# A change to a kernel

A Trainium2 kernel in Tile. Each change is traced through the code before it is run; then its result is given, and at the end why.

## The inputs

From the reference program:

~~~python
D_MODEL = 1024
BATCH = 1
SEQ = 512
DEPTH = 1
DEC_BATCH = 1
DEC_SEQ = 64
PAST_LEN = 512
CHUNK = 64
GM_CHUNK = 128
GM_GROUPS = 4
GM_WIDTH = D_MODEL // 2
GM_HEAD = GM_WIDTH // GM_GROUPS
GLA_HEADS = 4
GLA_KDIM = D_MODEL // 2
GLA_VDIM = D_MODEL
GLA_DK = GLA_KDIM // GLA_HEADS
GLA_DV = GLA_VDIM // GLA_HEADS
GLA_RANK = 16
GLA_TEMP = 16.0
D_FF = 2816
IN_COLS = 2 * GM_WIDTH + 2 * GLA_KDIM + 2 * GLA_VDIM + GLA_RANK + 2 * D_MODEL
ALPHA = (2.0 * DEPTH) ** 0.25
BETA = (8.0 * DEPTH) ** -0.25
EPS = 1e-5
kernel_name = "gmlp_gla_gated_parallel_deepnorm_macaron_stream"
_first_inputs = setup_inputs
_narrow_inputs = setup_inputs
~~~

The reference program's inputs, by name, type and shape:

~~~text
x_prompt: float32 [1, 512, 1024]
x_sample: float32 [1, 64, 1024]
state_gla: float32 [1, 1, 4, 128, 256]
ln_g: float32 [1, 3, 1024]
ln_b: float32 [1, 3, 1024]
ffn_w1: float32 [1, 2, 1024, 2816]
ffn_w3: float32 [1, 2, 1024, 2816]
ffn_w2: float32 [1, 2, 2816, 1024]
w_in: float32 [1, 1024, 6160]
gm_ln_g: float32 [1, 512]
gm_ln_b: float32 [1, 512]
gm_ws: float32 [1, 4, 128, 128]
gm_bs: float32 [1, 4, 128]
gla_wa2: float32 [1, 16, 512]
gla_ba: float32 [1, 512]
gla_norm_g: float32 [1, 256]
w_pa: float32 [1, 512, 1024]
w_pb: float32 [1, 1024, 1024]
w_o: float32 [1, 1024, 1024]
~~~

## The kernel

This version passes the check below. Parts that the changes do not touch are left out, as marked.

~~~python
from collections import deque
from contextlib import ExitStack
import numpy as np
import concourse.bass as bass
import concourse.tile as tile
from concourse import mybir
from concourse.masks import make_identity
F32 = mybir.dt.float32
F32R = mybir.dt.float32r
I32 = mybir.dt.int32
AF = mybir.ActivationFunctionType
ALU = mybir.AluOpType
PSUM = bass.MemoryType.PSUM
P = 128
D = 1024
KD = D // P
SEQ = 512
DEC = 64
NT = SEQ + DEC
NH = (256, 320)
OFF = (0, 256)
TILES = [(0, 128), (1, 128), (2, 128), (3, 128), (4, 64)]
FF = 2816
ALPHA = 2.0 ** 0.25
EPS = 1e-5
HEADS = 4
LNEXP = "natural_log_exp_and_others"
RANK = 16
C_U, C_ZV, C_Q, C_K, C_V, C_GG, C_GLR, C_GA, C_GB = 0, 512, 1024, 1536, 2048, 3072, 4096, 4112, 5136
FGROUPS = (
    [list(range(0, 4)), list(range(4, 10)), list(range(10, 16)), list(range(16, 22))],
    [list(range(0, 4)), list(range(4, 10)), list(range(10, 16)), list(range(16, 22))],
)
NPLAIN = (4, 4)
HT = NT // 2
KP = KD // 2
UB = 4
UW = UB * P
N_UNITS = 402
UNITS_FFN = 132
RING = 10
NEXT = 9
NSTG = 5
NSG = 6
LOADS = (("A11", (0,)), ("S1", (1, 2)), ("A12", (3,)), ("S3", (0, 1)), ("A22", (2,)))
NEARLY = 5
FIRST_QK = True
RATES = (2, 2)
DSTEP = (8, 4)
YM = (1, 2)
YV = (2, 3)
DMA_NS = 4500.0
def unit_plan():
    def ffn(j):
        plan = []
        for gi, fs in enumerate(FGROUPS[j]):
            npl = NPLAIN[j] if gi == 0 else 0
            plan += ["p"] * (4 * npl)
            plan += list("acdb") * (len(fs) - npl)
            plan += ["p"] * (KD * len(fs) // UB)
        return plan
    rest = N_UNITS - 2 * UNITS_FFN
    return ffn(0) + ["p"] * rest + ffn(1)
def prep_order(plan):
    out, u, old = [], 0, None
    while u < len(plan):
        if plan[u] == "p":
            if old is not None:
                out += [("P4", old), ("P3", old)]
                old = None
            out.append(("p", u))
            u += 1
            continue
        last = u + UB >= len(plan) or plan[u + UB] == "p"
        out += [("P1", u), ("P5", u)]
        if old is not None:
            out.append(("P4", old))
        out.append(("P6", u))
        if old is not None:
            out.append(("P3", old))
        out += [("P7", u), ("P2", u)] if last else [("P2", u), ("P7", u)]
        old = u
        u += UB
    assert old is None
    return out
PLAN = unit_plan()
ORDER = prep_order(PLAN)
def trunk(tc, xt, wst, par, gmr, wst_gm, wa2e, s0, y, sp, ss, gv):
# ... lines 89 to 91 left out
    def pool(name, bufs=1, **kw):
        return ctx.enter_context(tc.tile_pool(name=name, bufs=bufs, **kw))
    const = pool("const")
    main = pool("main")
    stg = pool("stg", bufs=NSTG)
    r0 = pool("r0", bufs=RING)
    tmp = pool("tmp")
    psm = pool("psm", bufs=5, space=PSUM)
    psg = pool("psg", bufs=3, space=PSUM)
    phase = ExitStack()
    def mm(out, lhsT, rhs, start, stop, **kw):
        c = 1 if rhs.dtype == F32R else 4
        st["t"] += 13.0 + c * rhs.shape[-1] / 2.4
        nc.tensor.matmul(out, lhsT=lhsT, rhs=rhs, start=start, stop=stop, **kw)
    def bank():
        return psg.tile([P, 512], F32, tag="g", name="gps")
    def act(out, in_, func, **kw):
        nc.scalar.activation(out=out, in_=in_, func=func, **kw)
    def tt(out, a, b, op):
        nc.vector.tensor_tensor(out=out, in0=a, in1=b, op=op)
    def stt(out, a, s, b, op0, op1):
        nc.vector.scalar_tensor_tensor(out=out, in0=a, scalar=s, in1=b, op0=op0, op1=op1)
    ident = const.tile([P, P], F32, tag="ident", name="ident")
    tri = const.tile([P, P], F32, tag="tri", name="tri")
    ones = const.tile([P, P], F32, tag="ones", name="ones")
    attb = const.tile([P, NT], F32, tag="attb", name="attb")
    prm = const.tile([P, 50], F32, tag="prm", name="prm")
    cst = const.tile([P, 4], F32, tag="cst", name="cst")
    b_one, b_eps, b_eps4 = cst[:, 0:1], cst[:, 1:2], cst[:, 2:3]
    def ln_g(i, d):
        return prm[:, i * 16 + d:i * 16 + d + 1]
    def ln_b(i, d):
        return prm[:, i * 16 + 8 + d:i * 16 + 8 + d + 1]
    AX = main.tile([P, KD, NT], F32, tag="A", name="A")
    A = [AX[:, :, OFF[h]:OFF[h] + NH[h]] for h in range(2)]
    PADB = 64
    XH = main.tile([P, KD * NT + PADB], F32R, tag="XH", name="XH")
    XL = main.tile([P, KD * NT + PADB], F32R, tag="XL", name="XL")
    def xs(h, k):
        c = k * NT + OFF[h]
        return XH[:, c:c + NH[h]], XL[:, c:c + NH[h]]
    def xq(k, e):
        c = k * NT + e * HT
        return XH[:, c:c + HT], XL[:, c:c + HT]
    sideq = deque()
    def step(n=1):
        for _ in range(n):
            while sideq:
                try:
                    next(sideq[0])
                    break
                except StopIteration:
                    sideq.popleft()
    def drain():
        while sideq:
            step()
    late = []
    def tick():
        now, late[:] = late[:], []
        for f in now:
            f()
    def flush():
        while late:
            tick()
    st = {"dma": 0, "prep": 0, "free": RING, "stg": NSTG, "sg": NSG, "part": 0, "sp": None, "ext": {}, "ext_end": 0, "rate": 2, "t": 0.0, "pick": min, "combined": False}
    early = {"pool": None}
    staged, slots, units, refs, taken, homes = {}, {}, {}, {}, {}, {}
    def dma_unit():
        u = st["dma"]
        if u >= N_UNITS:
            return False
        if early["pool"] is not None and u >= NSTG:
            t = early["pool"].tile([P, UW], F32, tag="G", name="stg", bufs=6)
            kind = None
        elif PLAN[u] == "a":
            what, us = LOADS[st["part"]]
            kind = "stg" if what in ("A11", "A22") else "sg"
            if st[kind] == 0:
                return False
            st[kind] -= 1
            if kind == "stg":
                t = stg.tile([P, UW], F32, tag="stg", name="stg")
            else:
                t = st["sp"].tile([P, UW], F32, tag="sg", name="sg", bufs=NSG)
            nc.sync.dma_start(out=t, in_=wst[u + us[0]])
            for i in us[1:]:
                nc.gpsimd.dma_start(out=t, in_=wst[u + i], accum_op=ALU.add)
            staged[what, u] = (t, st["t"] + DMA_NS * (len(us) - 1), kind)
            st["part"] += 1
            if st["part"] == len(LOADS):
                st["part"] = 0
                st["dma"] += UB
            return True
        else:
            if st["stg"] == 0:
# ... lines 187 to 189 left out
            t = stg.tile([P, UW], F32, tag="stg", name="stg")
        nc.sync.dma_start(out=t, in_=wst[u])
        staged["p", u] = (t, st["t"], kind)
        st["dma"] += 1
        return True
    def unstage(what, u):
        kind = staged.pop((what, u))[2]
        if kind is not None:
            st[kind] += 1
        while dma_unit():
            pass
    READS = {"p": ("p",), "P1": ("A11",), "P5": ("S1",), "P6": ("S1", "A11"), "P2": ("A12",), "P7": ("S3",),
             "P4": ("A22",), "P3": ("A12",)}
    def ready():
        if st["prep"] >= len(ORDER):
            return False
        part, u = ORDER[st["prep"]]
        if st["free"] == 0 and not (part == "p" and u < st["ext_end"] and st["ext"]):
            return False
        return all((i, u) in staged and st["t"] - staged[i, u][1] > DMA_NS for i in READS[part])
    def split(w, u=N_UNITS):
        if u < st["ext_end"] and st["ext"]:
            n = st["pick"](st["ext"])
            t = st["ext"].pop(n)
            homes[u] = (n, t)
        else:
            assert st["free"] > 0
            st["free"] -= 1
            t = r0.tile([P, 2, UW], F32R, tag="u", name="wu")
        act(t[:, 0, :], w, AF.Copy)
        return t
    def low(key, t, w, then=()):
        def f():
            if f in open_low:
                open_low.remove(f)
                tt(t[:, 1, :], w, t[:, 0, :].bitcast(F32), ALU.subtract)
                for g in then:
                    g()
        f.u = key
        open_low.append(f)
        late.append(f)
    open_low = []
    def lows():
        for f in open_low[:]:
            f()
    def prep():
        part, u = ORDER[st["prep"]]
        st["prep"] += 1
        if any((i, u) not in staged for i in READS[part]):
            lows()
        while any((i, u) not in staged for i in READS[part]):
            assert dma_unit(), (part, u)
        w = staged[READS[part][0], u][0]
        if part == "p":
            t = split(w, u)
            then = []
            if UNITS_FFN <= u < UNITS_FFN + KD // UB:
                t4 = t[:, :, :].rearrange("p e (j c) -> p e j c", c=P)
                then.append(lambda: nc.vector.tensor_copy(out=t4[:, 0, :, RANK:2 * RANK], in_=t4[:, 1, :, :RANK]))
            units[u] = t
            low((part, u), t, w, then + [lambda: unstage("p", u)])
            return
        then = []
        if part == "P6":
            lows()
            tt(w, w, staged["A11", u][0], ALU.add)
            unstage("A11", u)
        elif part == "P2":
            s2 = staged["S1", u][0]
            then = [lambda: tt(w, w, s2, ALU.add), lambda: unstage("S1", u)]
        elif part in ("P7", "P4", "P3"):
            then = [lambda: unstage(READS[part][0], u)]
        t = split(w)
        low((part, u), t, w, then)
        slots[part, u] = t
    def take(blocks, uses):
        base = len(specs)
        for s in blocks:
            u = len(specs) // UB
            specs.append(s)
            refs[u] = refs.get(u, 0) + uses
            taken[u] = taken.get(u, 0) + 1
        return list(range(base, len(specs)))
    def wblk(b, width=P):
        u, j = divmod(b, UB)
        while u not in units:
            prep()
        if any(f.u == ("p", u) for f in open_low):
            lows()
        t = units[u]
        return t[:, 0, j * P:j * P + width], t[:, 1, j * P:j * P + width]
    def release(blks):
        for b in blks:
            u = b // UB
            refs[u] -= 1
            if refs[u] == 0 and taken[u] == UB:
                del units[u]
                if u in homes:
                    n, t = homes.pop(u)
                    st["ext"][n] = t
                else:
                    st["free"] += 1
    def pump():
        for _ in range(st["rate"]):
            if ready():
                prep()
    def tgroup(blks, srcs, h, post, ns=1, stacked=False):
        tgroups([(blks, post)], srcs, h, 0, ns, stacked)
    def tgroups(some, srcs, h, tail, ns=1, stacked=False):
        last = len(srcs) - 1
        banks = []
        for _ in some:
            step(ns)
            banks.append(psm.tile([P, 512], F32, tag="mm", name="mps")[:, :NH[h]])
        for js in (range(last + 1 - tail), range(last + 1 - tail, last + 1)):
            for ps, (blks, _) in zip(banks, some):
                for j in js:
                    (xh, xl), (wh, wl) = srcs[j], wblk(blks[j])
                    mm(ps, wh, xh, j == 0, False, skip_group_check=tail > 0)
                    mm(ps, wh, xl, False, stacked and j == last, skip_group_check=tail > 0)
                    if not stacked:
                        mm(ps, wl, xh, False, j == last, skip_group_check=tail > 0)
        tick()
        for ps, (blks, post) in zip(banks, some):
            post(ps)
            release(blks)
            pump()
    def cols(name, c0, ks=range(KD), ncol=P):
        return [(name, k, c0, ncol) for k in ks]
    def xall(h):
        return [xs(h, k) for k in range(KD)]
    TERMS = {"P1": ("x", 0, 0), "P2": ("x", 1, 0), "P3": ("x", 1, 1), "P5": ("t", 0), "P6": ("t", 1),
             "P7": ("t", 2), "P4": ("t", 3)}
    def terms_task(tm):
        q = AX[:, :, :].rearrange("p (k e) n -> p e k n", e=2)
        b11, b12, b21, b22 = [[q[:, e, 2 * c:2 * c + 2, z * HT:(z + 1) * HT] for c in range(2)]
                              for e in range(2) for z in range(2)]
        t1 = [tmp.tile([P, 2, HT], F32, tag=f"t{c}", name="tf") for c in range(2)]
        t2 = [tmp.tile([P, 2, HT], F32, tag=f"t{2 + c}", name="tf") for c in range(2)]
        w = 2 * KP * HT
        def total(o, a, b, second):
            for c in range(2):
                if second:
                    stt(o[c], a[c], -1.0, b[c], ALU.mult, ALU.subtract)
                else:
                    tt(o[c], a[c], b[c], ALU.subtract)
        def parts(i, o):
            while any(n * 2 * UW < (i + 1) * w and (n + 1) * 2 * UW > i * w for n, _ in homes.values()):
                yield
            for c in range(2):
                act(tm[:, i, 0, 2 * c:2 * c + 2, :], o[c], AF.Copy)
            yield
            for c in range(2):
                tt(tm[:, i, 1, 2 * c:2 * c + 2, :], o[c], tm[:, i, 0, 2 * c:2 * c + 2, :].bitcast(F32), ALU.subtract)
        total(t1, b11, b12, False)
        total(t2, t1, b22, True)
        yield
        yield from parts(0, t1)
        total(t1, b22, b12, False)
        yield
        yield from parts(1, t2)
        total(t2, t2, b21, True)
        st["combined"] = True
        yield
        yield from parts(2, t1)
        yield from parts(3, t2)
    def run_sets(sets, tm):
        def product(su, part, ps, start, copy=None):
            step()
            while (part, su) not in slots:
                prep()
            if any(f.u == (part, su) for f in open_low):
                lows()
            t = slots.pop((part, su))
            what = TERMS[part]
            for kp in range(KP):
                c = kp * P
                wh, wl = t[:, 0, c:c + P], t[:, 1, c:c + P]
                if what[0] == "x":
                    xh, xl = xq(2 * kp + what[1], what[2])
                else:
                    xh, xl = tm[:, what[1], 0, kp, :], tm[:, what[1], 1, kp, :]
                mm(ps, wh, xh, start and kp == 0, False, skip_group_check=True)
                mm(ps, wh, xl, False, False, skip_group_check=True)
                mm(ps, wl, xh, False, kp == KP - 1, skip_group_check=True)
            if copy:
                copy = snap(ps, copy)
            tick()
            pump()
            late.append(freed)
            return copy
        def freed():
            st["free"] += 1
        def qbank():
            return psm.tile([P, 512], F32, tag="mm", name="mps")[:, :HT]
        def snap(ps, tag):
            t = (st["sp"] if tag[1] == "2" else tmp).tile([P, HT], F32, tag=tag, name="snap")
            act(t, ps, AF.Copy)
            return t
        old = None
        def p4(o):
            product(o["u"], "P4", o["X"], False)
            late.append(lambda: o["sink"](1, 0, o["X"]))
        def merge(o, i, e, s, ps):
            def f():
                tt(s, s, ps, ALU.add)
                o["sink"](i, e, s)
            late.append(f)
        def p3(o):
            product(o["u"], "P3", o["W"], False)
            merge(o, 0, 1, o["s2"], o["W"])
        for n, (blocks, sink) in enumerate(sets):
            u = len(specs) // UB
            assert len(specs) % UB == 0 and "".join(PLAN[u:u + UB]) == "acdb"
            for part in blocks:
                assert len(part) == UB
                specs.extend(part)
            o = {"u": u, "sink": sink}
            o["X"] = qbank()
            o["s1"] = product(u, "P1", o["X"], True, "s22")
            o["W"] = qbank()
            product(u, "P5", o["W"], True)
            if old:
                p4(old)
            o["s2"] = product(u, "P6", o["X"], False, f"s2{n % 2}")
            if old:
                p3(old)
            def p2(o):
                y = qbank()
                product(o["u"], "P2", y, True)
                merge(o, 0, 0, o["s1"], y)
            def p7(o):
                merge(o, 1, 1, product(o["u"], "P7", o["X"], False, "s11"), o["W"])
            for f in (p7, p2) if n == len(sets) - 1 else (p2, p7):
                f(o)
            old = o
        p4(old)
        p3(old)
        tick()
    def quarters(name, m):
        return [[(name, 2 * kp + j, (m + i) * P, P) for kp in range(KP)]
                for i, j in ((0, 0), (1, 0), (1, 1), (0, 1))]
    def ln_task(i, h, s1, eps_ap, eps, final):
        n = NH[h]
        for _ in range(1 if final else YM[h]):
            yield
        early_tab = i != 1 or h == 0
        last = final and h == 0
        if early_tab and not last:
            nc.scalar.preload_act_table_set(LNEXP)
        mp = bank()[:, :n]
        mm(mp, ones, s1, True, not last)
        if last:
            mm(mp, ones, A[h][:, KD - 1, :], False, True)
            vp = bank()[:, :n]
        sq = []
        for q in range(4):
            a2 = A[h][:, 2 * q:2 * q + 2, :]
            tt(a2, a2, mp.unsqueeze(1).to_broadcast([P, 2, n]), ALU.subtract)
            sq.append(tmp.tile([P, 2, n], F32, tag=f"t{q}", name="lnsq"))
            act(sq[q], a2, AF.Square)
            if last and q < 2:
                for e in range(2):
                    mm(vp, ones, sq[q][:, e, :], q + e == 0, False)
        if last:
            tt(sq[2], sq[2], sq[3], ALU.add)
            for e in range(2):
                mm(vp, ones, sq[2][:, e, :], False, e == 1)
        else:
            for q in (0, 2):
                tt(sq[q], sq[q], sq[q + 1], ALU.add)
            tt(sq[0], sq[0], sq[2], ALU.add)
            tt(sq[0][:, 0, :], sq[0][:, 0, :], sq[0][:, 1, :], ALU.add)
        for _ in range(YV[h]):
            yield
        if not early_tab:
            nc.scalar.preload_act_table_set(LNEXP)
        if not last:
            vp = bank()[:, :n]
            mm(vp, ones, sq[0][:, 0, :], True, True)
        r = tmp.tile([P, n], F32, tag="t1", name="lnr")
        w = tmp.tile([P, n], F32, tag="t2", name="lnw")
        act(r, vp, AF.Ln, bias=eps_ap)
        act(r, r, AF.Exp, scale=-0.5)
        stt(w, vp, eps, r, ALU.add, ALU.mult)
        stt(w, w, -0.5, r, ALU.mult, ALU.mult)
        stt(r, w, 1.5, r, ALU.add, ALU.mult)
        def low(d):
            xh, xl = xs(h, d)
            tt(xl, A[h][:, d, :], xh.bitcast(F32), ALU.subtract)
        dve_d = (3, 5, 7)
        for d0 in range(0, KD, 2):
            a2 = A[h][:, d0:d0 + 2, :]
            tt(a2, a2, r.unsqueeze(1).to_broadcast([P, 2, n]), ALU.mult)
            if d0 and not final:
                low(d0 - 2)
                low(d0 - 1)
            for d in (d0, d0 + 1):
                a = A[h][:, d, :]
                if final and d in (dve_d if last else (1, 3, 5, 7)):
                    nc.vector.tensor_scalar(out=a, in0=a, scalar1=ln_g(i, d), scalar2=ln_b(i, d),
                                            op0=ALU.mult, op1=ALU.add)
                else:
                    act(a, a, AF.Identity, scale=ln_g(i, d), bias=ln_b(i, d))
                if not final:
                    act(xs(h, d)[0], a, AF.Identity)
            if final:
                c0 = KD * OFF[h] + d0 * n
                nc.sync.dma_start(out=y[:, c0:c0 + 2 * n].rearrange("p (d n) -> p d n", n=n), in_=a2)
            ds = 2 if final else DSTEP[h]
            if d0 % ds == ds - 2 and d0 < KD - 2:
                yield
        if not final:
            low(KD - 2)
            low(KD - 1)
        if h == 1:
            st["rate"] = 2
    def tail_end(h):
        st["rate"] = RATES[h]
        if h == 1:
            drain()
    def new_s1(h):
        return tmp.tile([P, NH[h]], F32, tag=f"s1{h}", name="s1")
    def add_s1(s1, h, d, eng=None):
        if d:
            (eng or nc.gpsimd).tensor_tensor(out=s1, in0=A[h][:, 0, :] if d == 1 else s1, in1=A[h][:, d, :], op=ALU.add)
    def open_ext(tiles, end):
        st["ext"], st["ext_end"] = dict(enumerate(tiles)), end
    def open_tm(t, end):
        open_ext([t[:, i * 2 * UW:(i + 1) * 2 * UW].rearrange("p (e c) -> p e c", e=2) for i in range(NEXT)],
                 end)
    def close_ext():
        st["ext_end"] = 0
    def open_ffn(j):
        fp = phase.enter_context(tc.tile_pool(name=f"ffn{j}", bufs=1, reuse_waits="tile"))
        t = fp.tile([P, 4 * 2 * KP * HT], F32R, tag="tm", name="tm")
        open_tm(t, (0, N_UNITS - UNITS_FFN)[j] + 4 * NPLAIN[j])
        st["sp"] = fp
        return fp, t
    def ffn(j, i, fp, tt_):
        G = {}
        tm = tt_[:, :].rearrange("p (i e k n) -> p i e k n", i=4, e=2, k=KP)
        def new_g(f):
            if f not in G:
                G[f] = fp.tile([P, 2, NT], F32R, tag="G", name="G", bufs=6)
        def gate_sets(f):
            sa = {}
            def sink1(i, e, src):
                sa[i, e] = tmp.tile([P, 2, HT], F32, tag=f"t{2 * i + e}", name="sa")
                act(sa[i, e][:, 0, :], src, AF.Silu, scale=(1.0, -1.0)[i])
            def sink3(i, e, src):
                new_g(f + i)
                t = sa[i, e]
                if i:
                    stt(t[:, 1, :], src, -1.0, t[:, 0, :], ALU.mult, ALU.mult)
                else:
                    tt(t[:, 1, :], t[:, 0, :], src, ALU.mult)
                hi = G[f + i][:, 0, e * HT:(e + 1) * HT]
                act(hi, t[:, 1, :], AF.Copy)
                lo = G[f + i][:, 1, e * HT:(e + 1) * HT]
                late.append(lambda: tt(lo, t[:, 1, :], hi.bitcast(F32), ALU.subtract))
            return [(quarters(f"w1_{j}", f), sink1), (quarters(f"w3_{j}", f), sink3)]
        def gate(f, b1, b3, h):
            n, o = NH[h], OFF[h]
            new_g(f)
            s = fp.tile([P, 320], F32, tag="s", name="s", bufs=2)[:, :n]
            g = fp.tile([P, 320], F32, tag="gt", name="gt", bufs=2)[:, :n]
            def post1(ps):
                act(s, ps, AF.Silu)
            def post3(ps):
                tt(g, s, ps, ALU.mult)
                gh = G[f][:, 0, o:o + n]
                gl = G[f][:, 1, o:o + n]
                act(gh, g, AF.Copy)
                late.append(lambda: tt(gl, g, gh.bitcast(F32), ALU.subtract))
            tgroup(b1, xall(h), h, post1)
            tgroup(b3, xall(h), h, post3)
        def gsrc(fs, h):
            n, o = NH[h], OFF[h]
            return [(G[f][:, 0, o:o + n], G[f][:, 1, o:o + n]) for f in fs]
        s1eng = (nc.vector if i == 2 else None, None)
        def acc(gi, d, h, s1=None):
            def post(ps):
                a = A[h][:, d, :]
                if gi == 0:
                    stt(a, a, 2.0 * ALPHA, ps, ALU.mult, ALU.add)
                else:
                    tt(a, a, ps, ALU.add)
                if s1 is not None and not (i == 2 and h == 0 and d == KD - 1):
                    add_s1(s1, h, d, s1eng[h])
            return post
        groups = FGROUPS[j]
        st["combined"] = False
        for gi, fs in enumerate(groups):
            def t13(f):
                return (take(cols(f"w1_{j}", f * P), 2), take(cols(f"w3_{j}", f * P), 2))
            rest = fs
            if gi == 0:
                b13 = [t13(f) for f in fs[:NPLAIN[j]]]
                for h in range(2):
                    if h == 1:
                        drain()
                        close_ext()
                        sideq.append(terms_task(tm))
                    for f, (b1, b3) in zip(fs, b13):
                        gate(f, b1, b3, h)
                while not st["combined"]:
                    step()
                rest = fs[NPLAIN[j]:]
            if rest:
                drain()
                run_sets([q for f in rest[::2] for q in gate_sets(f)], tm)
            if gi == len(groups) - 1:
                open_tm(tt_, (UNITS_FFN, N_UNITS)[j])
            tail = 2 if rest else 1
            if gi < len(groups) - 1:
                bs = [take(cols(f"w2_{j}", d * P, fs), 2) for d in range(KD)]
                for d in range(0, KD, 2):
                    for h in range(2):
                        if d == 0:
                            flush()
                            tgroups([(bs[e], acc(gi, e, h)) for e in range(2)], gsrc(fs, h), h, tail)
                            flush()
                            continue
                        for e in range(2):
                            tgroup(bs[d + e], gsrc(fs, h), h, acc(gi, d + e, h))
                            flush()
            else:
                bs = [take(cols(f"w2_{j}", d * P, fs), 2) for d in range(KD)]
                flush()
                for e, h in enumerate((0, 1) if i == 0 else (1, 0)):
                    s1 = new_s1(h)
                    if e == 0:
                        tgroups([(bs[d], acc(gi, d, h, s1)) for d in range(2)], gsrc(fs, h), h, tail)
                        flush()
                    for d in range(2 - 2 * e, KD):
                        tgroup(bs[d], gsrc(fs, h), h, acc(gi, d, h, s1))
                        flush()
                    tail_end(e)
                    sideq.append(ln_task(i, h, s1, b_eps4, 4 * EPS, i == 2))
            G.clear()
    def rsqrt_newton(out, w, v, add, mul):
        stt(w, v, add, out, ALU.add, ALU.mult)
        stt(w, w, mul, out, ALU.mult, ALU.mult)
        stt(out, w, 1.5, out, ALU.add, ALU.mult)
    def mixer():
        close_ext()
        r1 = ExitStack()
        rp = r1.enter_context(tc.tile_pool(name="r1", bufs=RING, side="right", reuse_waits="tile"))
        open_ext([rp.tile([P, 2, UW], F32R, tag=f"r{i}", name="wu", bufs=1) for i in range(RING)],
                 UNITS_FFN + (18 if FIRST_QK else 14))
        mx = phase.enter_context(tc.tile_pool(name="mx", bufs=1, reuse_waits="tile"))
        lgn = mx.tile([P, 5, 512], F32, tag="T1", name="lgn")
        glr = mx.tile([P, 2, NT], F32, tag="X1", name="glr")
        glrT, wae = glr[0:2 * RANK + 1, 0, :], glr[0:2 * RANK + 1, 1, :512]
        qkv, ggs = {}, {}
        used, done = set(), set()
        def new_qkv(h):
            t = mx.tile([P, 2 * NT + 5 * 256], F32, tag=("T2", "T3")[h % 2], name="qkv")
            qkv[h] = (t[:, 0:NT], t[:, NT:2 * NT], t[:, 2 * NT:].rearrange("p (t c) -> p t c", c=256))
        def post_glr(h):
            def post(ps):
                nc.vector.tensor_copy(out=glrT[0:2 * RANK, OFF[h]:OFF[h] + NH[h]], in_=ps[0:2 * RANK, :])
            return post
        def post_q(hd, h):
            def post(ps):
                act(qkv[hd][0][:, OFF[h]:OFF[h] + NH[h]], ps, AF.Copy, scale=128.0 ** -0.5)
            return post
        def post_k(hd, h):
            def post(ps):
                nc.vector.tensor_copy(out=qkv[hd][1][:, OFF[h]:OFF[h] + NH[h]], in_=ps)
            return post
        def post_gg(hd, m, h):
            def post(ps):
                nc.scalar.copy(ggs[hd][:, m, OFF[h]:OFF[h] + NH[h]], ps)
            return post
        def nat_lhs(T, k):
            c = k * NT + T * P
            return XH[:, c:c + P], XL[:, c:c + P]
        def v_blocks(hd):
            return take([("w_in", k, C_V + hd * 256 + c, P) for k in range(KD) for c in (0, 128)], 5)
        def v_proj(hd, blks, tiles, ns):
            for T, tn in tiles:
                step(ns)
                ps = psm.tile([P, 512], F32, tag="mm", name="mps")[:, :256]
# ... lines 675 to 684 left out
        def proj(c0, post, ns=1):
            b = take(cols("w_in", c0), 2)
            for h in range(2):
                tgroup(b, xall(h), h, post(h), ns)
        def do_gg(hd):
            while hd - 1 not in done:
                step()
            new_gg(hd)
            for m in range(2):
                proj(C_GG + hd * 256 + m * P, lambda h: post_gg(hd, m, h))
        vgd = {}
        def do_zv():
            blks = take([("w_in", k, C_ZV + c * P, P) for k in range(KD) for c in range(4)], 5)
            zps = [psm.tile([P, 512], F32, tag="mm", name="mps") for _ in TILES]
            for q in range(4):
                for T, tn in TILES:
# ... lines 701 to 708 left out
                    if q == 3:
                        if T == 0:
                            vgd["vg"] = mx.tile([P, 5, 512], F32, tag="T1", name="vg")
                        vg = vgd["vg"]
                        if T % 2:
                            nc.vector.tensor_copy(out=vg[:tn, T, :], in_=zps[T][:tn, :])
                        else:
                            nc.scalar.copy(vg[:tn, T, :], zps[T][:tn, :])
                    release(blks[8 * q:8 * q + 8])
                tick()
                pump()
        def lg_task():
            nc.scalar.preload_act_table_set(LNEXP)
            for T, tn in TILES:
                a = bank()[:tn, :512]
                mm(a, glrT[:, T * P:T * P + tn], wae, True, True)
                t = tmp.tile([P, 512], F32, tag="t3", name="lgt")[:tn, :]
                act(t, a, AF.Abs)
                act(t, t, AF.Exp, scale=-1.0)
                act(t, t, AF.Ln, bias=b_one[:tn])
                stt(lgn[:tn, T, :], a, 0.0, t, ALU.min, ALU.subtract)
                yield
        def gla_task(hd):
            q, k, v = qkv[hd]
            bp = [bank()[:, :NH[0]], bank()[:, :NH[1]]]
            for T, tn in TILES:
                h = 0 if T < 2 else 1
                c = T * P - OFF[h]
                mm(bp[h][:, c:c + tn], lgn[:tn, T, hd * P:(hd + 1) * P], tri[:tn, :tn], True, True)
            eb = tmp.tile([P, NT], F32, tag="t0", name="eb")
            emb = tmp.tile([P, NT], F32, tag="t1", name="emb")
            kd = tmp.tile([P, 640], F32, tag="t2", name="kd")
            bls = tmp.tile([P, 2, 9], F32, tag="s11", name="bls")
            bl, ebl = bls[:, 0, :], bls[:, 1, :]
            for h, (c0, c1) in ((0, (0, 4)), (1, (4, 9))):
                bv = bp[h].rearrange("p (c t) -> p c t", t=64)
                nc.vector.tensor_copy(out=bl[:, c0:c1], in_=bv[:, :, 63])
                tt(kd[:, OFF[h]:OFF[h] + NH[h]].rearrange("p (c t) -> p c t", t=64),
                   bl[:, c0:c1].unsqueeze(2).to_broadcast([P, c1 - c0, 64]), bv, ALU.subtract)
            for h in range(2):
                o, n = OFF[h], NH[h]
                act(eb[:, o:o + n], bp[h], AF.Exp, scale=1.0 / 16)
                act(emb[:, o:o + n], bp[h], AF.Exp, scale=-1.0 / 16)
            nc.gpsimd.memset(kd[:, NT:640], 0.0)
            yield
            act(kd[:, :NT], kd[:, :NT], AF.Exp, scale=1.0 / 16)
            act(ebl, bl, AF.Exp, scale=1.0 / 16)
            tt(emb, emb, k, ALU.mult)
            tt(eb, eb, q, ALU.mult)
# ... lines 758 to 762 left out
            for T in range(4):
                mm(pa[:, T * P:(T + 1) * P], emb[:, T * P:(T + 1) * P], eb[:, T * P:(T + 1) * P], True, True)
            mm(p4[0:64, 128:192], emb[:, 512:576], eb[:, 512:576], True, True)
            for T in range(4):
                nc.tensor.transpose(pt[:, T * P:(T + 1) * P], kd[:, T * P:(T + 1) * P], ident)
            nc.tensor.transpose(p4[:, 0:128], kd[:, 512:640], ident)
            kdn = tmp.tile([P, 5, P], F32, tag="t3", name="kdn")
# ... lines 770 to 777 left out
            og = mx.tile([P, 2, NT], F32, tag="X2", name="og")
            S = mx.tile([P, 4, 256], F32, tag="X3", name="S")
            def kv_mm(c):
                T, r = c // 2, (c % 2) * 64
                kp = bank()[:, :256]
                mm(kp, kdn[r:r + 64, T, :], v[r:r + 64, T, :], True, True)
                return kp
            def kv_up(c, kp):
                so = S[:, (c + 1) % 4, :]
                if c == 0:
                    nc.vector.tensor_copy(out=so, in_=kp)
                else:
                    stt(so, S[:, c % 4, :], ebl[:, c:c + 1], kp, ALU.mult, ALU.add)
            def o_mm(T, tn):
                op = bank()
                for vt in range(2):
                    chunks = [c for c in range(2 * T, 2 * T + tn // 64) if c != 0]
                    mm(op[:, vt * P:vt * P + tn], v[:tn, T, vt * P:(vt + 1) * P],
                       attb[:tn, T * P:T * P + tn], True, not chunks)
                    for c in chunks:
                        slot = 1 if c == 8 else c % 4
                        o = vt * P + (c - 2 * T) * 64
                        mm(op[:, o:o + 64], S[:, slot, vt * P:(vt + 1) * P],
                           eb[:, c * 64:(c + 1) * 64], False, c == chunks[-1])
                return op
            def o_ev(T, tn, op):
                nc.scalar.copy(og[:, :, T * P:T * P + tn],
                               op[:, :256].rearrange("p (v c) -> p v c", v=2)[:, :, :tn])
            for T in range(4):
                kp = [kv_mm(2 * T), kv_mm(2 * T + 1)]
                op = o_mm(T - 1, P) if T else None
                for e in range(2):
                    kv_up(2 * T + e, kp[e])
# ... lines 811 to 825 left out
            sq = [tmp.tile([P, NT], F32, tag=("t1", "t2")[vt], name="osq") for vt in range(2)]
# ... lines 827 to 831 left out
            yv = tmp.tile([P, NT], F32, tag="t3", name="rms")
            wv = tmp.tile([P, NT], F32, tag="t0", name="rmw")
            for h in range(2):
                o, n = OFF[h], NH[h]
                mp = bank()[:, :n]
                mm(mp, ones, sq[0][:, o:o + n], True, True)
                act(yv[:, o:o + n], mp, AF.Ln, scale=4.0, bias=b_eps)
                act(yv[:, o:o + n], yv[:, o:o + n], AF.Exp, scale=-0.5)
                rsqrt_newton(yv[:, o:o + n], wv[:, o:o + n], mp, EPS / 4, -2.0)
            yield
            gg = ggs[hd]
            act(gg, gg, AF.Silu)
            nc.scalar.preload_act_table_set(LNEXP)
            for vt in range(2):
# ... lines 846 to 848 left out
            c0 = 2 * hd * NT
            hi = ohi[:, c0:c0 + 2 * NT]
            ogf = og[:, :, :].rearrange("p v t -> p (v t)")
            nc.scalar.copy(hi, ogf)
            tt(olo[:, c0:c0 + 2 * NT], ogf, hi.bitcast(F32), ALU.subtract)
            done.add(hd)
        nc.gpsimd.memset(glrT, 1.0)
        nc.gpsimd.dma_start(out=wae, in_=wa2e)
        new_qkv(0)
        def new_gg(hd):
            ggs[hd] = mx.tile([P, 2, NT], F32, tag="X0", name="gg")
        new_gg(0)
        first = [(cols("w_in", C_GLR, ncol=RANK), post_glr)]
        first.append((cols("w_in", C_Q), lambda h: post_q(0, h)))
        first.append((cols("w_in", C_K), lambda h: post_k(0, h)))
        for m in range(2):
            first.append((cols("w_in", C_GG + m * P), lambda h, m=m: post_gg(0, m, h)))
        if FIRST_QK:
            new_qkv(1)
            first.append((cols("w_in", C_Q + P), lambda h: post_q(1, h)))
            first.append((cols("w_in", C_K + P), lambda h: post_k(1, h)))
        fb = [take(c, 2) for c, _ in first]
        vb = v_blocks(0)
        for h in range(2):
            if h == 1:
                v_proj(0, vb, TILES[:2], 1)
                drain()
                sideq.append(lg_task())
                sideq.append(gla_task(0))
            for b, (_, post) in zip(fb, first):
                tgroup(b, xall(h), h, post(h), stacked=post is post_glr)
        v_proj(0, vb, TILES[2:], 1)
        r1.close()
        mo = phase.enter_context(tc.tile_pool(name="mo", bufs=1, side="right", reuse_waits="tile"))
        ohi = mo.tile([P, KD * NT], F32R, tag="ohi", name="ohi")
        olo = mo.tile([P, KD * NT], F32R, tag="olo", name="olo")
        for hd in range(1, HEADS):
            if hd > 1:
                while hd - 2 not in used:
                    step()
            if hd > 1 or not FIRST_QK:
                new_qkv(hd)
                proj(C_Q + hd * P, lambda h: post_q(hd, h))
                proj(C_K + hd * P, lambda h: post_k(hd, h))
            v_proj(hd, v_blocks(hd), TILES, 1)
            sideq.append(gla_task(hd))
            if hd > 1:
                do_gg(hd - 1)
        do_zv()
        do_gg(3)
        u = mx.tile([P, 4, NT], F32, tag="T2", name="u")
        def post_u(m, h):
            return lambda ps: act(u[:, m, OFF[h]:OFF[h] + NH[h]], ps, AF.Gelu)
        for m in range(4):
            proj(C_U + m * P, lambda h: post_u(m, h))
        drain()
        oa = {}
        def gm_task():
            vg = vgd["vg"]
            grow = tmp.tile([P, 512], F32, tag="t0", name="grow")
            brow = tmp.tile([P, 512], F32, tag="t1", name="brow")
            bsr = tmp.tile([P, 4, P], F32, tag="t2", name="bsr")
            wsm = tmp.tile([P, 4, P], F32, tag="t3", name="wsm")
# ... lines 912 to 919 left out
            sm = tmp.tile([P, 50], F32, tag="s10", name="sm")
# ... lines 921 to 930 left out
            act(rs, mv[:, :, 1], AF.Ln, bias=b_eps)
            act(rs, rs, AF.Exp, scale=-0.5)
            rsqrt_newton(rs, rw, mv[:, :, 1], EPS, -0.5)
            for T, tn in TILES:
                r = vg[:tn, T, :]
                nc.vector.tensor_scalar(out=r, in0=r, scalar1=mv[:tn, T, 0:1], scalar2=rs[:tn, T:T + 1],
                                        op0=ALU.subtract, op1=ALU.mult)
                tt(r, r, grow[:tn], ALU.mult)
                tt(r, r, brow[:tn], ALU.add)
# ... lines 940 to 949 left out
            oa["hi"] = mx.tile([P, 4 * NT], F32R, tag="T1", name="oahi")
            oa["lo"] = mx.tile([P, 4 * NT], F32R, tag="T3", name="oalo")
# ... lines 952 to 958 left out
        sgb = [mx.tile([P, 2, NT], F32, tag=f"X{e}", name="sgb") for e in range(4)]
        def msl(d, h):
            return sgb[d // 2][:, d % 2, OFF[h]:OFF[h] + NH[h]]
# ... lines 962 to 965 left out
        def do_ga(d):
            def post(h):
                def f(ps):
                    t = tmp.tile([P, 320], F32, tag=f"t{2 * (d % 2) + h}", name="sga")[:, :NH[h]]
                    act(t, ps, AF.Sigmoid)
                    sga[d, h] = t
                return f
            proj(C_GA + d * P, post)
# ... lines 974 to 985 left out
                def post(ps):
                    tt(msl(d, h), msl(d, h), ps, ALU.mult)
                    tt(msl(d, h), msl(d, h), sga[d, h], ALU.add)
                    if d >= 6:
                        conv(d, h)
                tgroup(b, src, h, post)
        def conv(d, h):
            mh, ml = xs(h, d)
            act(mh, msl(d, h), AF.Copy)
            tt(ml, msl(d, h), mh.bitcast(F32), ALU.subtract)
        def conv_task():
            for d in range(6):
                for h in range(2):
                    conv(d, h)
                yield
# ... lines 1001 to 1009 left out
    def out_proj():
        bs = [take([("w_o", k, d * P, P) for k in range(KD)], 2) for d in range(KD)]
        for h in range(2):
            s1 = new_s1(h)
            for d in range(KD):
                def post(ps):
                    a = A[h][:, d, :]
                    stt(a, a, ALPHA, ps, ALU.mult, ALU.add)
                    add_s1(s1, h, d)
                tgroup(bs[d], xall(h), h, post)
            tail_end(h)
            sideq.append(ln_task(1, h, s1, b_eps, EPS, False))
    with tc.manual_schedule():
        n0, n1 = KD * NH[0], KD * NH[1]
        def load_x(h, c, e):
            n = NH[h]
            src = xt[:, h * n0 + c:h * n0 + e].rearrange("p (d n) -> p d n", n=n)
            nc.sync.dma_start(out=A[h][:, c // n:e // n, :], in_=src)
# ... lines 1028 to 1088 left out
def kernel(**inputs):
# ... lines 1090 to 1092 left out
    def dmaj(a):
        return a.reshape(a.shape[0], KD, P).transpose(2, 1, 0)
# ... lines 1095 to 1111 left out
    ins = {k: nc.dram_tensor(k, s, F32, kind="ExternalInput").ap() for k, s in shapes.items()}
    outs = {k: nc.dram_tensor(k, s, F32, kind="ExternalOutput").ap() for k, s in
# ... lines 1114 to 1135 left out
~~~

## The check

Each version is built for the chip and then run in the instruction-level simulator with its race detector on. The run must end, and the outputs must be finite and agree with the reference within bounds. A version can fail by a data race, a semaphore race, a deadlock, NaN or inf, wrong values, a read of memory that it has not written, or a refusal by the build. The simulator fills memory that was never written with NaN and refuses most reads of bytes that still belong to an earlier tile. Tile gives a tile its slot at its first write; tiles of one tag take their slots in the order in which the code first writes them, while other ready work may be reordered; a deadlock over slots is found when the kernel is built. The race detector takes semaphore waits and drains, with what follows from them, as order. Queue order serves between TensorE's matmuls and transposes, except in the row-tile case below; on another engine it does not order a compute instruction's write after an earlier compute instruction's read, whatever the distance. It also counts as data races, when nothing orders them, two engines on one PSUM bank and 32-partition quadrant, reads included; two matmuls from different row tiles of one tiling mode into one bank and quadrant; and two Pool instructions in which different Q7 cores both read or both write the same 16 partitions, the cores being counted from each operand's start partition. A wait on an engine's compute instruction covers its earlier compute instructions. Most reads of SBUF or PSUM bytes last written under another tensor's name are refused, padding included.

## Change 1, to the kernel above

~~~diff
--- before.py
+++ after.py
@@ -31,7 +31,7 @@
     [list(range(0, 4)), list(range(4, 10)), list(range(10, 16)), list(range(16, 22))],
     [list(range(0, 4)), list(range(4, 10)), list(range(10, 16)), list(range(16, 22))],
 )
-NPLAIN = (4, 4)
+NPLAIN = (2, 4)
 HT = NT // 2
 KP = KD // 2
 UB = 4
@@ -160,7 +160,7 @@
         u = st["dma"]
         if u >= N_UNITS:
             return False
-        if early["pool"] is not None and u >= NSTG:
+        if early["pool"] is not None and u >= NSTG and PLAN[u] == "p":
             t = early["pool"].tile([P, UW], F32, tag="G", name="stg", bufs=6)
             kind = None
         elif PLAN[u] == "a":
@@ -216,22 +216,31 @@
             assert st["free"] > 0
             st["free"] -= 1
             t = r0.tile([P, 2, UW], F32R, tag="u", name="wu")
-        act(t[:, 0, :], w, AF.Copy)
         return t
-    def low(key, t, w, then=()):
+    def parts(key, t, w, then=(), now=True):
+        todo = [lambda: act(t[:, 0, :], w, AF.Copy), lambda: second()]
+        def second():
+            tt(t[:, 1, :], w, t[:, 0, :].bitcast(F32), ALU.subtract)
+            open_low.remove(f)
+            for g in then:
+                g()
         def f():
-            if f in open_low:
-                open_low.remove(f)
-                tt(t[:, 1, :], w, t[:, 0, :].bitcast(F32), ALU.subtract)
-                for g in then:
-                    g()
-        f.u = key
+            if todo:
+                todo.pop(0)()
+            if todo:
+                late.append(f)
+        def rest():
+            while todo:
+                todo.pop(0)()
+        f.u, f.rest = key, rest
         open_low.append(f)
+        if now:
+            todo.pop(0)()
         late.append(f)
     open_low = []
     def lows():
         for f in open_low[:]:
-            f()
+            f.rest()
     def prep():
         part, u = ORDER[st["prep"]]
         st["prep"] += 1
@@ -247,7 +256,7 @@
                 t4 = t[:, :, :].rearrange("p e (j c) -> p e j c", c=P)
                 then.append(lambda: nc.vector.tensor_copy(out=t4[:, 0, :, RANK:2 * RANK], in_=t4[:, 1, :, :RANK]))
             units[u] = t
-            low((part, u), t, w, then + [lambda: unstage("p", u)])
+            parts((part, u), t, w, then + [lambda: unstage("p", u)])
             return
         then = []
         if part == "P6":
@@ -260,7 +269,7 @@
         elif part in ("P7", "P4", "P3"):
             then = [lambda: unstage(READS[part][0], u)]
         t = split(w)
-        low((part, u), t, w, then)
+        parts((part, u), t, w, then, part != "P6")
         slots[part, u] = t
     def take(blocks, uses):
         base = len(specs)
@@ -382,6 +391,8 @@
             st["free"] += 1
         def qbank():
             return psm.tile([P, 512], F32, tag="mm", name="mps")[:, :HT]
+        def ybank():
+            return psg.tile([P, 512], F32, tag="g", name="mps")[:, :HT]
         def snap(ps, tag):
             t = (st["sp"] if tag[1] == "2" else tmp).tile([P, HT], F32, tag=tag, name="snap")
             act(t, ps, AF.Copy)
@@ -406,7 +417,7 @@
                 specs.extend(part)
             o = {"u": u, "sink": sink}
             o["X"] = qbank()
-            o["s1"] = product(u, "P1", o["X"], True, "s22")
+            o["s1"] = product(u, "P1", o["X"], True, f"s2{2 + n % 2}")
             o["W"] = qbank()
             product(u, "P5", o["W"], True)
             if old:
@@ -415,7 +426,7 @@
             if old:
                 p3(old)
             def p2(o):
-                y = qbank()
+                y = ybank()
                 product(o["u"], "P2", y, True)
                 merge(o, 0, 0, o["s1"], y)
             def p7(o):
@@ -535,8 +546,13 @@
         def gate_sets(f):
             sa = {}
             def sink1(i, e, src):
-                sa[i, e] = tmp.tile([P, 2, HT], F32, tag=f"t{2 * i + e}", name="sa")
-                act(sa[i, e][:, 0, :], src, AF.Silu, scale=(1.0, -1.0)[i])
+                t = sa[i, e] = tmp.tile([P, 2, HT], F32, tag=f"t{2 * i + e}", name="sa")
+                def f():
+                    act(t[:, 0, :], src, AF.Silu, scale=(1.0, -1.0)[i])
+                if (i, e) == (1, 0):
+                    f()
+                else:
+                    late.append(f)
             def sink3(i, e, src):
                 new_g(f + i)
                 t = sa[i, e]
@@ -544,10 +560,11 @@
                     stt(t[:, 1, :], src, -1.0, t[:, 0, :], ALU.mult, ALU.mult)
                 else:
                     tt(t[:, 1, :], t[:, 0, :], src, ALU.mult)
-                hi = G[f + i][:, 0, e * HT:(e + 1) * HT]
-                act(hi, t[:, 1, :], AF.Copy)
-                lo = G[f + i][:, 1, e * HT:(e + 1) * HT]
-                late.append(lambda: tt(lo, t[:, 1, :], hi.bitcast(F32), ALU.subtract))
+                hi, lo = [G[f + i][:, n, e * HT:(e + 1) * HT] for n in range(2)]
+                def first():
+                    act(hi, t[:, 1, :], AF.Copy)
+                    late.append(lambda: tt(lo, t[:, 1, :], hi.bitcast(F32), ALU.subtract))
+                late.append(first)
             return [(quarters(f"w1_{j}", f), sink1), (quarters(f"w3_{j}", f), sink3)]
         def gate(f, b1, b3, h):
             n, o = NH[h], OFF[h]
@@ -620,9 +637,10 @@
                 for e, h in enumerate((0, 1) if i == 0 else (1, 0)):
                     s1 = new_s1(h)
                     if e == 0:
-                        tgroups([(bs[d], acc(gi, d, h, s1)) for d in range(2)], gsrc(fs, h), h, tail)
+                        nt = 2 if i == 0 else 3
+                        tgroups([(bs[d], acc(gi, d, h, s1)) for d in range(nt)], gsrc(fs, h), h, tail)
                         flush()
-                    for d in range(2 - 2 * e, KD):
+                    for d in range(0 if e else nt, KD):
                         tgroup(bs[d], gsrc(fs, h), h, acc(gi, d, h, s1))
                         flush()
                     tail_end(e)
~~~

### Trace

1. The hunks, in order.
 - `NPLAIN = (2, 4)`: FFN 0 group 0 becomes 2 plain blocks plus one pair through `run_sets`.
 - `dma_unit`: the early "G" tiles only for PLAN "p" units.
 - `split`/`low` become `split`/`parts`: the ACT copy moves into a two-step late function; `lows` calls `f.rest`.
 - `prep`: P6's copy is deferred (`part != "P6"`).
 - `ybank`: the P2 output moves from psm "mm" to psg "g".
 - `s1` snapshots alternate tags "s22"/"s23".
 - `sink1`: Silu deferred a tick, except (1, 0). `sink3`: the hi copy one tick later, the lo after it.
 - Last group: `nt` = 2 or 3 banks in `tgroups`.

2. Plan and order. Group 0: 8 "p", two "acdb" (units 8 to 15), then 8 "p" for w2; 24 units as before (16+8). Other groups: 24+12=36, three times 108; total 132 = `UNITS_FFN`. `prep_order` gives for u=8: P1 P5 P6 P2 P7; for u=12 (`last`): P1 P5 P4(8) P6 P3(8) P7 P2, then P4 P3. `run_sets` with two sets requests the same sequence: (p2, p7) for n=0, (p7, p2) for n=1, then `p4(old)`, `p3(old)`. `rest[::2]` = [2], and `gate_sets(2)` covers f=2, 3. The assert `"".join(PLAN[u:u + UB]) == "acdb"` holds at u=8 and 12.

3. Are the terms ready for group 0? `open_tm` end is 0+8; units 0 to 7 take 8 of 9 views of `tm`. `parts(i, o)` in `terms_task` is a local name, so the new outer `parts` does not replace it. It yields while `homes` overlap; after both plain blocks at h=1 every reference is released. `while not st["combined"]: step()` followed by `drain()` finishes all four terms before `run_sets`, and before `acc` changes A.

4. Early staging. Units 0 to 4 take the five stg buffers, 5 to 7 take "G" tiles. At u=8 the branch is "a", `what` = A11, kind "stg", and `if st[kind] == 0: return False` holds it until one frees. How the early caller loops is in left-out lines and is not judged. Nine or more "G" tiles would rotate, but three stages plus G[0] to G[3] is seven; the seventh takes unit 5's slot, read already by unit 5's copy and subtract.

5. `parts` by hand. With `now`: the copy is issued, `todo` = [second], f in `late`. The next tick pops `second`, which subtracts, removes f, runs `then`. If `lows` ran first, `todo` is empty and the late call does nothing; no double removal. For P6: tick 1 copies, tick 2 subtracts. Can a matmul read an unwritten t? `product` tests `f.u == (part, su)` in `open_low` and calls `lows`, which runs both steps; f stays listed until `second`. So every read follows both writes.

6. P6's later read of S1. P6 does `tt(w, w, staged["A11", u][0], ALU.add)` at once, after `lows()` has completed P5's read of the old S1. P2 writes only A12 (`tt(w, w, s2, ALU.add)`), so S1 keeps its value for P6. Yet when P6 and P2 are prepared in one pump (first set of a group), tick 1 runs P6's copy, then P2's `second` and `unstage("S1", u)`, which may let `dma_unit` issue S1 of u+8 as the seventh "sg" tile while P6's subtract is only issued at tick 2. Is that a lost read or a deadlock?

7. Following it. The old tile is still an operand of the subtract, so its slot is not released before that; the DMA on the sync queue waits. The subtract needs only P6's copy (ACT, already issued) and S1. Does VectorE or ScalarE get an instruction before it that needs the new tile? The new S1 is first read by P5 of u+8, much later in `ORDER`, after P7(u), P1, P5 and more of the next set; `ready` also requires more than 4500 ns on the modelled clock. A forced `prep` missing a stage runs `lows()` first. In the w2 phase `flush()` runs both ticks back to back. Nothing ahead of the subtract on VectorE or ScalarE needs the new DMA, so no cycle appears. This remains the point with least margin, since the counter `st["sg"]` no longer guarantees that the last read was issued first.

8. r0. P6's t is first written a tick after its `tile()` call; a neighbour's t may be written first. `st["free"]` was decremented at `split`, so at most ten are live, and `freed` follows each product's matmuls.

9. PSUM. 5+3 banks, unchanged. X and W now use two of psm per set; X(n-1), W(n-1), X(n), W(n) are four live of five. X(n-1)'s last reader is `sink(1, 0, X)`: `sink1` calls `f()` at once for (1, 0), `sink3` reads `src` at once. W's reader is in `merge`, one tick after. y has three psg banks; `drain()` precedes `run_sets`, so no side task holds "g". `y` is read by the merge at the next tick. No TensorE row tiles change; the Trainium skill's PSUM page makes access by two engines to the same bank and 32-partition quadrant at the same time an error, and these reads stay Tile-tracked dependencies on the same tile.

10. Snapshots with the later Silu. s1: P1 writes, the merge follows P2's next tick, Silu one tick later, which for (p2, p7) is P1's tick of the next set. That set's snap comes before the tick, hence "s23"; the same tag returns only at n+2. s2{n%2}: written at P6(n), read around P7 or P2 of n+1, rewritten at P6(n+2). s11: written at P7(n), merged at P1(n+1), Silu at P5(n+1), rewritten at P7(n+1). All reads are issued before the rewrite.

11. `sa` and G. `sink1(0, 1)` of set 0 runs after P3(8): merge at P7's tick, Silu at P2's tick; `sink3(0, 1)` comes with the final `tick()`. `sink3(1, 1)` of set 1 merges at P2's tick, after set 0's Silu (1, 1) at P5's tick. After the last `tick()`, `flush()` repeats until `late` is empty, so hi and lo of all G are written before `gsrc` matmuls. Across pairs a "t" tag is rewritten a set after its lo read.

12. Space, bytes per partition. const about 4096; main 18432+2*18688=55808; stg 10240; r0 40960; tmp 4*2560+1024+1280=12544: sum 123648. ffn: tm 36864, sg 12288, G 27648, s and gt 5120, s20 to s23 4*1152=4608: 86528. Total 210176, against about 208 KiB = 212992 usable by the SBUF page. The mixer at 48128+40960=89088 is larger already, and unchanged.

13. `nt` = 3 for i=2. Three psm banks of five; 18 blocks, five units held. `range(0 if e else nt, KD)` covers 3 to 7 for e=0 and 0 to 7 for e=1; `nt` is set at e=0. `open_tm` adds nine weight slots, so `assert st["free"] > 0` has room. Sums add d=0, 1, 2 in order.

14. Weighing. Nothing certain was found. The riskiest access is P6's subtract from S1 after the staging credit has gone back; it closes because the tile stays allocated through its last accessor and nothing ahead of the subtract needs the new DMA. A slot deadlock at build is the remaining risk, then the left-out early loop. The forecast is a pass.

Verdict before the run: it passes the check (chance of passing: 77 in 100).

### Result

The version passed the check.

## Why change 1 passed

A near version deadlocked:

~~~text
DeadlockException: Deadlock detected!
Tile stg_631 (needed by I-632, InstDMACopy from kernel.py::191) is waiting for a slot of tag 'stg' (without tag= or offset=, a tile's tag is its name) of pool 'stg' (bufs=5); all of that tag's slots are held by stg_193, stg_321, stg_453, stg_456, stg_589.
Tile snap_608 (needed by I-609, InstActivation from kernel.py::109) is waiting for a slot of tag 's22' of pool 'ffn0' (bufs=1); all of that tag's slots are held by snap_520.
If the tiles on a line above must be live at the same time, raise bufs= for their tag or give some of them another tag.
  line 1133, in kernel: with tile.TileContext(nc) as tc:
~~~

From that version to this one:

~~~diff
--- before.py
+++ after.py
@@ -418,5 +418,5 @@
             o = {"u": u, "sink": sink}
             o["X"] = qbank()
-            o["s1"] = product(u, "P1", o["X"], True, "s22")
+            o["s1"] = product(u, "P1", o["X"], True, f"s2{2 + n % 2}")
             o["W"] = qbank()
             product(u, "P5", o["W"], True)
~~~

The change postpones most of `sink1`'s Silus: `act(t[:, 0, :], src, AF.Silu, ...)` now goes through `late.append(f)` unless `(i, e) == (1, 0)`. Its `src` for (0, 0) is the P1 snapshot `o["s1"]`.

In a gate's first set the order is P2, then P7. P7's `tick()` runs P2's merge, and the Silu enters `late` for the next tick, which belongs to P1 of the second set. But `product` does `copy = snap(ps, copy)` before `tick()`. So the second set's snapshot is issued ahead of the Silu that last reads the first set's.

With one tag "s22" of one buffer, that snapshot would need a slot whose last reader stands behind it in the code. `f"s2{2 + n % 2}"` gives it "s23"; "s22" returns only two sets later, after the Silu. The kernel before the change could keep one "s22" because `sink1` issued the Silu inside the merge, before the next P1.

The near version differs only in that line. Its message says `snap_608`, needed by an InstActivation, waits for 's22' held by `snap_520`; likely these are the snapshots of the second and first set. The wait for `stg_631` likely follows from it. The rule, that a tag's tile waits until a slot is free, comes from the check's text and the message.

On a chip. No chip run of this version is shown, and a pass in the simulator leaves that open.

The trace in hindsight. The forecast was right. Step 10 decided it: "That set's snap comes before the tick, hence "s23"" is the order that the near version's message bears out. The last step ranked another place first, P6's subtract from S1 after its staging credit has gone back. The pass settles, in the simulator, the doubts about that access, the "g" banks and three banks at once. One clause is false: step 4 says that "Nine or more "G" tiles would rotate", but the tag has `bufs=6`, so the seventh already reuses a slot, as the same sentence goes on to say. Recounted: 24 + 3 × 36 = 132 units, and 123648 + 86528 = 210176 bytes. Step 4 left the early caller open because its lines are left out.

To carry over. When a read of a tile is postponed to a later tick, check whether the next tile of the same tag is now written ahead of that read in the code, and whether the tag has a buffer for both.
